# A change to a kernel

A Trainium2 kernel in Tile. Each change is traced through the code before it is run; then its result is given, and at the end why.

## The inputs

From the reference program:

~~~python
D_MODEL = 1024
BATCH = 1
SEQ = 1024
DEPTH = 1
GLA_HEADS = 4
GLA_DK = 64
GLA_DV = 128
GLA_RANK = 16
GLA_GATE_TEMP = 16.0
GLA_CHUNK = 64
GLA_WIDTH = GLA_HEADS * GLA_DV
DIFF_HEADS = 4
DIFF_DH = 64
DIFF_DV = 2 * DIFF_DH
DIFF_WIDTH = DIFF_HEADS * DIFF_DV
Q_BLOCK = 128
MIX_WIDTH = GLA_WIDTH + DIFF_WIDTH
REL_BUCKETS = 32
REL_MAX_DIST = 128
D_FF = 2816
CONV_WIDTH = 3
N_MOD = 6
EPS = 1e-6
IN_SIZES = (
    GLA_HEADS * GLA_DK,
    GLA_HEADS * GLA_DK,
    GLA_WIDTH,
    GLA_WIDTH,
    GLA_RANK,
    GLA_RANK,
    DIFF_HEADS * 2 * DIFF_DH,
    DIFF_HEADS * 2 * DIFF_DH,
    DIFF_WIDTH,
)
IN_TOTAL = sum(IN_SIZES)
kernel_name = "hymba_gla_diffattn_convffn_encoder"
_first_inputs = setup_inputs
_narrow_inputs = setup_inputs
~~~

The reference program's inputs, by name, type and shape:

~~~text
x: float32 [1, 1024, 1024]
c: float32 [1, 1024]
positions: int32 [1, 1024]
w_ada: float32 [1, 1024, 6144]
b_ada: float32 [1, 6144]
attn_norm_w: float32 [1, 1024]
w_in: float32 [1, 1024, 3104]
gla_dec_w_fwd: float32 [1, 16, 256]
gla_dec_b_fwd: float32 [1, 256]
gla_dec_w_bwd: float32 [1, 16, 256]
gla_dec_b_bwd: float32 [1, 256]
gla_norm_w: float32 [1, 512]
diff_lambda_q1: float32 [1, 64]
diff_lambda_k1: float32 [1, 64]
diff_lambda_q2: float32 [1, 64]
diff_lambda_k2: float32 [1, 64]
diff_norm_w: float32 [1, 128]
rel_bias_table: float32 [32, 4]
w_out: float32 [1, 1024, 1024]
ffn_norm_w: float32 [1, 1024]
w_up: float32 [1, 1024, 5632]
conv_w: float32 [1, 3, 5632]
conv_b: float32 [1, 5632]
w_down: float32 [1, 2816, 1024]
final_norm_w: float32 [1024]
~~~

## The kernel

This version passes the check below. Parts that the changes do not touch are left out, as marked.

~~~python
from contextlib import ExitStack
import concourse.bass as bass
import concourse.tile as tile
from concourse import mybir
from concourse.masks import make_identity
from concourse._compat import with_exitstack
F32 = mybir.dt.float32
F32R = mybir.dt.float32r
I32 = mybir.dt.int32
AF = mybir.ActivationFunctionType
ALU = mybir.AluOpType
AX = mybir.AxisListType
PSUM = bass.MemoryType.PSUM
P = 128
L = 1024
D = 1024
KT = D // P
NTT = L // P
TH = 512
GH = 4
DK = 64
DV = 128
# ... lines 23 to 31 left out
LAM_INIT = 0.2
INV_SQRT = 0.125
TEMP = 16.0
OFF_QG, OFF_KG, OFF_VG, OFF_RG = 0, 256, 512, 1024
OFF_LRF = 1536
OFF_QD, OFF_KD, OFF_VD = 1568, 2080, 2592
NREL = 2 * L - 1
PITCH = 2 * L
FAST_HEAD = P * (PITCH + 1) + PITCH
GEN0 = DH_HEADS * FAST_HEAD
GEN_BLK = P * PITCH
# ... lines 43 to 48 left out
    for _ in gen:
        pass
class Filler:
    def __init__(self, gens):
        self.gens = list(gens)
    def step(self, n=1):
        while n > 0 and self.gens:
            try:
                next(self.gens[0])
# ... lines 58 to 64 left out
def hymba_kernel(ctx, tc, ins, bounds, out):
    nc = tc.nc
    V, S, G, T = nc.vector, nc.scalar, nc.gpsimd, nc.tensor
    x = ins["x"][0]
    w_ada = ins["w_ada"][0]
    w_in = ins["w_in"][0]
# ... lines 71 to 73 left out
    cp = ctx.enter_context(tc.tile_pool(name="cp", bufs=1))
    sp = ctx.enter_context(tc.tile_pool(name="sp", bufs=2))
    pp = ctx.enter_context(tc.tile_pool(name="pp", bufs=1, space=PSUM))
    hp = ctx.enter_context(tc.tile_pool(name="hp", bufs=1))
    sk_t = tc.dram_tile([SK_SIZE], F32, name="sk")
    o_d = tc.dram_tile([2, 2, 2 * GH, P, TH], F32, name="o_d")
    lr_d = tc.dram_tile([64, L], F32, name="lr_d")
    gqk_d = tc.dram_tile([2, 2, P, L], F32, name="gqk_d")
    g2_d = tc.dram_tile([GH, 2, P, L], F32, name="g2_d")
    v_d = tc.dram_tile([GH, P, NTT, P], F32, name="v_d")
# ... lines 84 to 87 left out
    x1_d = tc.dram_tile([NTT, P, D], F32, name="x1_d")
    g_d = tc.dram_tile([NFT, P, L], F32, name="g_d")
    N_BIG, NW, N_SCR = 38, 6, {"half": 5, "sum": 4, "c1": 1}
    PAIR = [P, 2, TH]
    def big(name, dt=F32, shape=None, tag="big"):
        return hp.tile(shape or [P, L], dt, name=name, tag="big", bufs=N_BIG)
    def half(name, dt=F32, shape=None, tag="half"):
        return sp.tile(shape or [P, TH], dt, name=name, tag=tag, bufs=N_SCR[tag])
    def raw_tile(name, shape=None):
        return big(f"raw_{name}", F32, shape or [P, 4, 256])
    def w_tile(name, which, shape):
        return sp.tile(shape, F32R, name=f"w{which}_{name}", tag=f"w{which}", bufs=NW)
    def mm_ps(name, shape=None, tag="mm"):
        return pp.tile(shape or [P, TH], F32, name=name, tag=tag, bufs=2)
    def s_ps(name):
        return pp.tile([P, L], F32, name=name, tag="S", bufs=2)
    def small(name, n=1, bufs=4):
        return sp.tile([P, n], F32, name=name, tag=name.rstrip("0123456789_"), bufs=bufs)
    tsl = lambda i: slice(i * TH, (i + 1) * TH)
    psl = lambda i: slice(i * P, (i + 1) * P)
    F, B = slice(0, DK), slice(DK, P)
    ident = cp.tile([P, P], F32, name="ident")
    make_identity(nc, ident)
    inv_dv = cp.tile([P, P], F32, name="inv_dv")
    G.memset(inv_dv, 1.0 / DV)
    eps_c = cp.tile([P, 1], F32, name="eps_c")
    G.memset(eps_c, EPS)
    one_c = cp.tile([P, 1], F32, name="one_c")
    G.memset(one_c, 1.0)
    NPOS = 93
    pos_t = half("pos_t")
    n_pos = iter(range(10))
    def pos_tile(dt):
        n = next(n_pos)
        return pos_t[0:NPOS, 16 * n:16 * n + 11].bitcast(dt)
    pos_a, pos_b = pos_tile(I32), pos_tile(I32)
    posr = ins["positions"]
    nc.sync.dma_start(out=pos_a, in_=posr[0, 0:L - 1].rearrange("(p n) -> p n", n=11))
    nc.sync.dma_start(out=pos_b, in_=posr[0, 1:L].rearrange("(p n) -> p n", n=11))
    rows1 = half("rows1")[0:64, 0:P]
    vec = lambda ap: ap.rearrange("(n p) -> n p", p=P)
    S.dma_start(out=rows1[0:8], in_=vec(ins["c"][0]))
# ... lines 130 to 135 stand in the diff
    def load_ada(part, jj, tile_of, qs=(0, 1)):
        t = []
        for q in qs:
            w = tile_of(f"wada{part}_{jj}_{q}")
            nc.sync.dma_start(
                out=w,
                in_=w_ada[tsl(q), part * D + jj * 256: part * D + (jj + 1) * 256]
                .rearrange("(k p) n -> p k n", p=P))
            t.append(w)
# ... lines 145 to 151 stand in the diff
        hi_f = pos_tile(F32)
        lo_f = pos_tile(F32)
        V.tensor_scalar(out=part_i, in0=src, scalar1=16, scalar2=None, op0=ALU.arith_shift_right)
        V.tensor_copy(out=hi_f, in_=part_i)
        V.tensor_scalar(out=part_i, in0=src, scalar1=65535, scalar2=None, op0=ALU.bitwise_and)
        V.tensor_copy(out=lo_f, in_=part_i)
        hi_lo.append((hi_f, lo_f))
    dpos = pos_tile(F32)
    dlo = pos_tile(F32)
    V.tensor_tensor(out=dpos, in0=hi_lo[1][0], in1=hi_lo[0][0], op=ALU.subtract)
    V.tensor_tensor(out=dlo, in0=hi_lo[1][1], in1=hi_lo[0][1], op=ALU.subtract)
    V.scalar_tensor_tensor(out=dpos, in0=dpos, scalar=65536.0, in1=dlo, op0=ALU.mult, op1=ALU.add)
    V.tensor_scalar(out=dlo, in0=dpos, scalar1=1.0, scalar2=None, op0=ALU.not_equal)
    nmis = cp.tile([NPOS, 1], F32, name="nmis")
    V.tensor_reduce(out=nmis, in_=dlo, axis=AX.X, op=ALU.max)
    mis_ps = mm_ps("mis_ps")
    T.matmul(mis_ps[0:1, 0:1], nmis, one_c[0:NPOS], start=True, stop=True)
    flag_f = cp.tile([1, 1], F32, name="flag_f")
    V.tensor_scalar(out=flag_f, in0=mis_ps[0:1, 0:1], scalar1=0.5, scalar2=None, op0=ALU.is_gt)
    flag_i = cp.tile([1, 1], I32, name="flag_i")
    V.tensor_copy(out=flag_i, in_=flag_f)
    gen = nc.values_load(flag_i[0:1, 0:1], min_val=0, max_val=1,
                         skip_runtime_bounds_check_because="the flag is the 0 or 1 of a comparison")
    tab_in = ins["rel_bias_table"]
# ... lines 176 to 186 stand in the diff
    V.tensor_copy(out=cols, in_=cps[:, 0:64])
    attn_w, b_ada = cols[:, 8:16], cols[:, 16:64]
    silc = cp.tile([P, 8], F32, name="silc")
    S.activation(silc, cols[:, 0:8], AF.Exp, scale=-1.0)
    V.tensor_scalar(out=silc, in0=silc, scalar1=1.0, scalar2=None, op0=ALU.add)
    V.reciprocal(out=silc, in_=silc)
    V.tensor_tensor(out=silc, in0=silc, in1=cols[:, 0:8], op=ALU.mult)
    modc = cp.tile([P, 48], F32, name="modc")
# ... lines 195 to 205 stand in the diff
            if k == 0:
                V.tensor_scalar(out=acc, in0=w, scalar1=silc[:, 0:1], scalar2=None, op0=ALU.mult)
# ... lines 208 to 224 stand in the diff
        tile_ = load(*halves[0])
        yield
        last = None
        for n, (part, jj, q) in enumerate(halves):
            now = tile_
            if n + 1 < len(halves):
                tile_ = load(*halves[n + 1])
            if q == 0:
# ... lines 233 to 242 stand in the diff
            nc.sync.dma_start(out=t, in_=w_ada[tsl(q), part * D + b * P:part * D + (b + 1) * P]
                              .rearrange("(k p) n -> p k n", p=P))
            return t
        pieces = [(b, q) for b in range(KT) for q in range(2)]
        tile_ = load(*pieces[0])
        for n, (b, q) in enumerate(pieces):
            yield
# ... lines 250 to 252 left out
            if q == 0:
                acc = sp.tile([P, P], F32, name=f"acc{part}_{b}", tag="acc", bufs=2)
            ada_half(acc, q, now)
            if q == 1:
                ps = mm_ps(f"ada_ps{part}_{b}")
                T.matmul(ps[:, 0:1], acc, one_c, start=True, stop=True)
                c = part * 8 + b
                V.tensor_tensor(out=modc[:, c:c + 1], in0=ps[:, 0:1], in1=b_ada[:, c:c + 1], op=ALU.add)
    def gate_row(part, row):
        for j in range(KT):
            ps = mm_ps(f"gate_ps{part}_{j}")
            c = part * 8 + j
            T.matmul(ps[:, 0:P], modc[:, c:c + 1].to_broadcast([P, P]), ident, start=True, stop=True)
            S.copy(out=row[:, psl(j)], in_=ps[:, 0:P])
        return row
    def rstd_of(src, name, junk=None):
        if junk is None:
            junk = big(f"junk_{name}")
        ss = small(f"ss_{name}")
        S.activation(junk, src, AF.Square, accum_out=ss)
        lv = small(f"lv_{name}")
        S.activation(lv, ss, AF.Ln, scale=1.0 / D, bias=eps_c)
        rs = small(f"rs_{name}")
        S.activation(rs, lv, AF.Exp, scale=-0.5)
        return rs, junk
# ... lines 278 to 287 stand in the diff
        if i % 2 == 0:
            cb[(blk, i // 2)] = [big(f"{blk}_{c}{i}", F32R, PAIR) for c in ("hi", "lo")]
        hi, lo = cb[(blk, i // 2)]
        split(hi[:, i % 2, :], lo[:, i % 2, :], src, eng)
    def sums_1(cb, i, b11, b12, eng):
        t1 = half(f"t1_{i}")
        V.tensor_tensor(out=t1, in0=b12, in1=b11, op=ALU.subtract)
        put(cb, "t1", i, t1, eng)
    def sums_2(cb, i, b11, b12, b21, b22, engs):
        V.tensor_tensor(out=b12, in0=b22, in1=b12, op=ALU.subtract)
        put(cb, "t3", i, b12, engs[0])
        V.tensor_tensor(out=b11, in0=b12, in1=b11, op=ALU.add)
        put(cb, "t2", i, b11, engs[1])
        V.tensor_tensor(out=b21, in0=b21, in1=b11, op=ALU.subtract)
        put(cb, "t4", i, b21, engs[2])
    tags = {"n": 0, "of": ("mm", "ao")}
    def strassen(cb, a, name, dst, done, nat=False):
        shape = [P, 2, 256] if nat else [P, TH]
        tps = range(2 if nat else 1)
        def block(src, n):
            res = []
            for c in tps:
                hi, lo = [w_tile(f"{name}{n}_{c}", x, [P, 2, 256] if nat else [P, 4, P]) for x in ("hi", "lo")]
                split(hi, lo, src[:, 2 * c:2 * c + 2, :] if nat else src, G)
                res.append((hi, lo))
            return res
        def prod(w, b, tp, n):
            tag = tags["of"][tags["n"] % len(tags["of"])]
            tags["n"] += 1
            ps = mm_ps(f"st_{name}{n}_{tp}", shape, tag)
            if not nat:
                hi, lo = w[0]
                for i in range(4):
                    bh, bl = cb[(b, i // 2)]
                    mm3(ps, hi[:, i, :], lo[:, i, :], bh[:, i % 2, :], bl[:, i % 2, :], i == 0, i == 3)
                return ps
            for e in range(2):
                for i in range(4):
                    bh, bl = cb[(b, i // 2)]
                    hi, lo = w[i // 2]
                    ts = psl(2 * tp + e)
                    mm3(ps[:, e, :], bh[:, i % 2, ts], bl[:, i % 2, ts], hi[:, i % 2, :], lo[:, i % 2, :],
                        i == 0, i == 3)
            return ps
        add = lambda o, p, q: V.tensor_tensor(out=o, in0=p, in1=q, op=ALU.add)
        sub = lambda o, p, q: V.tensor_tensor(out=o, in0=p, in1=q, op=ALU.subtract)
        def put_out(b, th, tp, p, q):
            o = dst(b, th, tp)
            add(o, p, q)
            done(b, th, tp, o)
        (a11, a12), (a21, a22) = a
        s1, s2 = [[half(f"s{i}_{name}_{tp}", F32, shape, "sum") for tp in tps] for i in range(2)]
        w = block(a11, 1)
        for tp in tps:
            S.copy(out=s1[tp], in_=prod(w, "b11", tp, 1))
            yield
        w = block(a12, 2)
        for tp in tps:
            put_out(0, 0, tp, prod(w, "b21", tp, 2), s1[tp])
            yield
        c1 = big(f"c1_{name}", F32, [P, 4, 256]) if nat else half(f"c1_{name}", F32, [P, 4, P], "c1")
        add(c1, a21, a22)
        sub(a21, a11, a21)
        sub(a11, c1, a11)
        w = block(a11, 6)
        sub(a12, a12, a11)
        for tp in tps:
            add(s1[tp], prod(w, "t2", tp, 6), s1[tp])
            yield
        w = block(a21, 7)
        for tp in tps:
            add(s2[tp], prod(w, "t3", tp, 7), s1[tp])
            yield
        w = block(c1, 5)
        for tp in tps:
            p5 = prod(w, "t1", tp, 5)
            put_out(1, 1, tp, p5, s2[tp])
            add(s1[tp], p5, s1[tp])
            yield
        w = block(a22, 4)
        for tp in tps:
            put_out(1, 0, tp, prod(w, "t4", tp, 4), s2[tp])
            yield
        w = block(a12, 3)
        for tp in tps:
            put_out(0, 1, tp, prod(w, "b22", tp, 3), s1[tp])
            yield
    def w_chunks(pieces, name, row=None):
        raw = raw_tile(name)
# ... lines 377 to 380 left out
        for c in range(2):
            hi = w_tile(f"{name}_{c}", "hi", [P, 2, 256])
            lo = w_tile(f"{name}_{c}", "lo", [P, 2, 256])
            split(hi[:, :, 0:n], lo[:, :, 0:n], raw[:, 2 * c:2 * c + 2, 0:n], G)
            res.append((hi, lo))
        return res
    def rows_load(ap, name):
        raw = raw_tile(name, [P, 2, TH])
        nc.sync.dma_start(out=raw, in_=ap.rearrange("(k p) n -> p k n", p=P))
        return raw
    def rows_split(raw, row, name, mul_eng):
        res = []
        for i in range(2):
            hi = w_tile(f"{name}_{i}", "hi", [P, TH])
            lo = w_tile(f"{name}_{i}", "lo", [P, TH])
            mul_eng.tensor_tensor(out=raw[:, i, :], in0=raw[:, i, :], in1=row, op=ALU.mult)
            split(hi, lo, raw[:, i, :], G)
            res.append((hi, lo))
        return res
    def w_in_half(ranges, q, name):
        return w_chunks([(o, w_in[tsl(q), c0:c0 + n].rearrange("(k p) n -> p k n", p=P))
                         for o, c0, n in ranges], f"{name}_{q}")
    def w_in_unit(ranges, name):
        return w_in_half(ranges, 0, name) + w_in_half(ranges, 1, name)
    def wk(chunks, k):
        hi, lo = chunks[k // 2]
        return hi[:, k % 2, :], lo[:, k % 2, :]
    def mm3(ps, wh, wl, rh, rl, first, last):
        T.matmul(ps, wh, rh, start=first, stop=False)
        T.matmul(ps, wh, rl, start=False, stop=False)
        T.matmul(ps, wl, rh, start=False, stop=last)
    GQK = lambda pr: [(0, OFF_QG + pr * P, P), (P, OFF_KG + pr * P, P)]
    def xn_in_place(t):
        junk = half(f"sqx{t}").bitcast(mybir.dt.bfloat16)
        rs, _ = rstd_of(xt[t], f"xa{t}", junk)
        V.tensor_scalar(out=xt[t], in0=xt[t], scalar1=rs, scalar2=None, op0=ALU.mult)
    hb = {}
    hf = {}
    def blk(j, th):
        return f"b{j // 4 + 1}{th + 1}"
# ... lines 421 to 453 stand in the diff
    bnd = cp.tile([2 * BUCKETS, 2], F32, name="bnd")
    def load_smalls():
        for rs_, nm in ((slice(0, 8), "ffn_norm_w"), (slice(8, 12), "gla_norm_w"), (slice(12, 13), "diff_norm_w")):
            nc.sync.dma_start(out=rows2[rs_], in_=vec(ins[nm][0]))
        for i, nm in enumerate(("gla_dec_b_fwd", "gla_dec_b_bwd")):
            nc.sync.dma_start(out=rows2[13:17, i * DK:(i + 1) * DK], in_=ins[nm][0].rearrange("(h d) -> h d", d=DK))
        for i, nm in enumerate(("diff_lambda_q1", "diff_lambda_k1", "diff_lambda_q2", "diff_lambda_k2")):
            nc.sync.dma_start(out=lam_r[:, i, :], in_=ins[nm])
# ... lines 462 to 514 stand in the diff
        S.copy(out=tabs, in_=tabr.unsqueeze(2).to_broadcast([2 * BUCKETS, DH_HEADS, P]))
        lo_sl = slice(BUCKETS, 2 * BUCKETS)
        V.tensor_tensor(out=tabs[lo_sl],
                        in0=tabr[lo_sl].unsqueeze(2).to_broadcast([BUCKETS, DH_HEADS, P]),
                        in1=tabs[lo_sl].bitcast(F32), op=ALU.subtract)
        oh = []
        for c in range(2):
# ... lines 522 to 530 left out
            oh.append(o)
        for h in range(DH_HEADS):
            for c in range(2):
                tb = big(f"tb{h}_{c}")
                ps = s_ps(f"tb_ps{h}_{c}")
                for n in range(2):
                    T.matmul(ps[:, tsl(n)], tabs[:, h, :], oh[c][0:64, tsl(n)], start=True, stop=True)
                S.copy(out=tb, in_=ps)
                w = L if c == 0 else L - 1
                base = h * FAST_HEAD + c * L
                dst = sk_t[base:base + P * (PITCH + 1)].rearrange("(p r) -> p r", r=PITCH + 1)[:, 0:w]
                nc.sync.dma_start(out=dst, in_=tb[:, 0:w])
    def load_bias(h, qb):
        t = big(f"bias{h}_{qb}")
        f_off = h * FAST_HEAD + (L - 1) - P * qb
        g_off = GEN0 + (h * NTT + qb) * GEN_BLK
        off = nc.s_assert_within(f_off + gen * (g_off - f_off), 0, SK_SIZE - GEN_BLK,
                                 skip_runtime_bounds_check_because="both offsets are constants of the shapes")
# ... lines 549 to 568 stand in the diff
            if cols[0][1] == P:
                raw = raw_tile(f"{name}_{q}")
                halves = [raw[:, :, 0:P], raw[:, :, P:2 * P]]
            else:
                halves = [raw_tile(f"{name}_{q}{b}") for b in range(2)]
            for b, (c0, n) in enumerate(cols):
                nc.sync.dma_start(out=halves[b], in_=w_in[tsl(q), c0:c0 + n].rearrange("(k p) n -> p k n", p=P))
                a[b][q] = halves[b]
        return a
    def gen_gqk(pr):
        def done(b, th, tp, o):
            nc.sync.dma_start(out=gqk_d[b, pr, :, tsl(th)], in_=o)
        a = w_in_blocks([(OFF_QG + pr * P, P), (OFF_KG + pr * P, P)], f"gqk{pr}")
        return lambda: strassen(hb, a, f"gqk{pr}", lambda b, th, tp: half(f"gqk{pr}_{b}_{th}"), done)
    def gen_qk(h):
        def done(b, th, tp, u):
            hi = half(f"qk_hi{h}_{b}_{th}", F32R)
            lo = u.bitcast(F32R)
            if b == 0:
                S.activation(hi, u, AF.Copy, scale=-INV_SQRT)
                V.scalar_tensor_tensor(out=lo, in0=u, scalar=-INV_SQRT, in1=hi.bitcast(F32),
                                       op0=ALU.mult, op1=ALU.subtract)
            else:
                split(hi, lo, u, V)
            for c, t in enumerate((hi, lo)):
                src = t.bitcast(F32)
                if b == 1:
                    nc.sync.dma_start(out=k_d[h, :, c * DK:(c + 1) * DK, tsl(th)], in_=src)
                    continue
                for sw in range(2):
                    p0 = (c ^ sw) * DK
                    nc.sync.dma_start(out=q_d[h, sw::2, p0:p0 + DK, tsl(th)], in_=src)
        a = w_in_blocks([(OFF_QD + h * P, P), (OFF_KD + h * P, P)], f"qk{h}")
        return lambda: strassen(hb, a, f"qk{h}", lambda b, th, tp: half(f"qk_u{h}_{b}_{th}"), done)
    def gen_gr(pr):
        def done(b, th, tp, u):
            r = half(f"gr{pr}_{b}_{th}")
            S.activation(r, u, AF.Abs)
            S.activation(r, r, AF.Exp, scale=-1.0)
            S.activation(r, r, AF.Ln, bias=one_c)
            V.scalar_tensor_tensor(out=r, in0=u, scalar=0.0, in1=r, op0=ALU.min, op1=ALU.subtract)
            S.activation(r, r, AF.Exp)
            G.tensor_tensor(out=r, in0=r, in1=u, op=ALU.mult)
            nc.sync.dma_start(out=r_d[2 * pr + b, :, tsl(th)], in_=r)
        a = w_in_blocks([(OFF_RG + pr * 256, P), (OFF_RG + pr * 256 + P, P)], f"gr{pr}")
        return lambda: strassen(hb, a, f"gr{pr}", lambda b, th, tp: half(f"gr_u{pr}_{b}_{th}"), done)
    def gen_v(off, name, done):
        a = w_in_blocks([(off, 256), (off + 256, 256)], name)
        return lambda: strassen(hb, a, name, lambda b, th, tp: half(f"{name}_{b}_{th}_{tp}", F32, [P, 2, 256]), done, True)
    def gv_done(b, th, tp, o):
        t0 = 4 * th + 2 * tp
        for i in range(2):
            nc.sync.dma_start(out=v_d[2 * b + i, :, t0:t0 + 2, :], in_=o[:, :, psl(i)])
# ... lines 622 to 625 left out
    def load_vd(pr):
        vd[pr] = [big(f"vd{pr}_{g}", shape=[P, 4, 256]) for g in range(2)]
        for g in range(2):
            nc.sync.dma_start(out=vd[pr][g], in_=vd_d[pr, g])
# ... lines 630 to 643 left out
    def att_probs(h, qb):
        q4 = q_of.pop((h, qb))[:, :, psl(qb % 2)]
        bias = b_of.pop((h, qb))
        pr, zs = [], []
# ... lines 648 to 661 left out
    def att_T(h, qb, on_pool):
        pr, zs = pend_p.pop((h, qb))
        f = small(f"rb_{h}_{qb}")
        V.reciprocal(out=f, in_=zs[1])
        V.scalar_tensor_tensor(out=f, in0=zs[0], scalar=nlam, in1=f, op0=ALU.mult, op1=ALU.mult)
# ... lines 667 to 674 left out
            ps = mm_ps(f"aT_ps{h}_{qb}_{g}", [P, 4, P], "ao")
# ... lines 676 to 682 left out
        V.reciprocal(out=r0, in_=zs[0])
# ... lines 684 to 688 left out
        th, i = qb // 4, qb % 4
        if i == 0:
            o_of[(h, th)] = (half(f"on{h}_{th}", shape=[P, 4, P], tag="sum"), small(f"oss_{h}_{th}", 4, 2))
        on, ss = o_of[(h, th)]
        aT, r0 = aT_of.pop((h, qb))
        o_ps = mm_ps(f"o{h}_{qb}", [P, P], "ao")
        for k in range(KT):
            T.matmul(o_ps, aT[:, k, :], vd[h // 2][k // 4][:, k % 4, psl(h % 2)], start=(k == 0), stop=(k == KT - 1))
        V.tensor_scalar(out=on[:, i, :], in0=o_ps, scalar1=r0, scalar2=None, op0=ALU.mult)
# ... lines 698 to 703 left out
        S.activation(ss, ss, AF.Ln, scale=1.0 / DIFF_DV, bias=eps_c)
        S.activation(ss, ss, AF.Exp, scale=-0.5)
        G.tensor_tensor(out=on, in0=on, in1=ss.unsqueeze(2).to_broadcast([P, 4, P]), op=ALU.mult)
# ... lines 707 to 710 left out
        h, th, on = fin_o.pop()
        ps = mm_ps(f"oT_ps{h}_{th}", [P, 4, P], "ao")
# ... lines 713 to 723 left out
        S.activation(hi, ps, AF.Copy, scale=dw08)
        V.scalar_tensor_tensor(out=lo, in0=ps, scalar=dw08, in1=hi.bitcast(F32), op0=ALU.mult, op1=ALU.subtract)
# ... lines 726 to 732 left out
    def gla_decay_consts():
# ... lines 734 to 744 left out
        lr = big("lrT")[0:64]
        nc.sync.dma_start(out=lr, in_=lr_d)
        return dec, rmask.rearrange("p n c -> p (n c)"), lr
    def gen_gla_pre(h, gdc):
        dec, rm, lr = gdc
        pr, hh = h // 2, h % 2
# ... lines 751 to 755 left out
        S.activation(la, z, AF.Identity, bias=dec_b[:, h:h + 1])
        S.activation(ab, la, AF.Abs)
        S.activation(ab, ab, AF.Exp, scale=-1.0)
        S.activation(ab, ab, AF.Ln, bias=one_c)
        V.tensor_scalar(out=la, in0=la, scalar1=0.0, scalar2=None, op0=ALU.min)
        G.tensor_tensor(out=la, in0=la, in1=ab, op=ALU.subtract)
        yield
        V.tensor_tensor_scan(out=ab[F], data0=rm[F], data1=la[F], initial=0.0, op0=ALU.mult, op1=ALU.add)
        V.tensor_tensor_scan(out=ab[B, ::-1], data0=rm[B, ::-1], data1=la[B, ::-1], initial=0.0,
                             op0=ALU.mult, op1=ALU.add)
        S.activation(la, ab, AF.Exp, scale=1.0 / TEMP)
        S.activation(ab, ab, AF.Exp, scale=-1.0 / TEMP)
        eqv = la.rearrange("p (n c) -> p n c", c=CH)
        V.tensor_copy(out=dc_all[F, h, :], in_=eqv[F, :, CH - 1])
        V.tensor_copy(out=dc_all[B, h, :], in_=eqv[B, :, 0])
        V.tensor_copy(out=dc_sh[F, h, 1:NCH], in_=dc_all[F, h, 0:NCH - 1])
        V.tensor_copy(out=dc_sh[B, h, 0:NCH - 1], in_=dc_all[B, h, 1:NCH])
# ... lines 773 to 787 left out
        G.affine_select(out=mf_f, in_=mf_f, pattern=[[1, P]], base=0, channel_multiplier=-1,
                        compare_op=ALU.is_ge, fill=0.0)
        G.memset(mf_f[F, DK:P], 0.0)
        G.affine_select(out=mb_f, in_=mb_f, pattern=[[-1, P]], base=-1, channel_multiplier=1,
                        compare_op=ALU.is_ge, fill=0.0)
# ... lines 793 to 795 left out
        V.tensor_copy(out=mf, in_=mf_f)
        V.tensor_copy(out=mb, in_=mb_f)
# ... lines 798 to 800 left out
    def gla_tile(what, h, shape=None):
        return big(f"g{what}{h}", F32, shape)
    gla_of = {}
    def gen_gla_state(h):
        k2, vt, q2 = gla_tile("k", h), gla_tile("v", h, [P, NTT, P]), gla_tile("q", h)
# ... lines 806 to 813 left out
        G.tensor_tensor(out=q3.rearrange("p (n c) -> p n c", c=CH), in0=q2.rearrange("p (n c) -> p n c", c=CH),
                        in1=dc_sh[:, h, :].unsqueeze(2).to_broadcast([P, NCH, CH]), op=ALU.mult)
# ... lines 816 to 838 left out
        slot = lambda half_, n: st[n % 2][half_, n // 2, :]
# ... lines 840 to 853 left out
    def gen_gla_out(h, gmc):
        mf, mb, att2 = gmc
        k2, vt, q2, q3, st = gla_of.pop(h)
        r_t = gla_tile("r", h)
        nc.sync.dma_start(out=r_t, in_=r_d[h])
        def scores(th):
            pf = mm_ps(f"pf{h}_{th}", [P, 4, P])
            pb = mm_ps(f"pb{h}_{th}", [P, 4, P])
            for i in range(4):
                cs = psl(4 * th + i)
                T.matmul(pf[:, i, :], k2[F, cs], q2[F, cs], start=True, stop=True)
            for i in range(4):
                cs = psl(4 * th + i)
                T.matmul(pb[:, i, :], k2[B, cs], q2[B, cs], start=True, stop=True)
            V.copy_predicated(att2, mf.unsqueeze(1).to_broadcast([P, 4, P]), pf)
            V.copy_predicated(att2, mb.unsqueeze(1).to_broadcast([P, 4, P]), pb)
        def values(th):
            o_ps = mm_ps(f"go{h}_{th}")
            for i in range(4):
                tt = 4 * th + i
                T.matmul(o_ps[:, psl(i)], vt[:, tt, :], att2[:, i, :], start=True, stop=False)
                for e in range(2):
                    n = 2 * tt + e
                    T.matmul(o_ps[:, i * P + e * CH:i * P + (e + 1) * CH], st[n % 2][:, n // 2, :],
                             q3[:, n * CH:(n + 1) * CH], start=False, stop=(e == 1))
            o = half(f"go{h}_{th}")
            S.copy(out=o, in_=o_ps)
            sq = half(f"gsq{h}_{th}")
            S.activation(sq, o, AF.Square)
            return o, sq
        def norm(th, o, sq):
            ms = mm_ps(f"ms{h}_{th}")
            T.matmul(ms, inv_dv, sq, start=True, stop=True)
            S.activation(sq, ms, AF.Ln, bias=eps_c)
            S.activation(sq, sq, AF.Exp, scale=-0.5)
            V.scalar_tensor_tensor(out=o, in0=o, scalar=gla_w[:, h:h + 1], in1=sq, op0=ALU.mult, op1=ALU.mult)
            G.tensor_tensor(out=o, in0=o, in1=r_t[:, tsl(th)], op=ALU.mult)
            hi = half(f"ohi{h}_{th}", F32R)
            lo = o.bitcast(F32R)
            split(hi, lo, o, G)
# ... lines 894 to 906 left out
    def gen_conv():
        rr = ins["conv_w"][0].rearrange("t (f p) -> (t f) p", p=P)
        cb = ins["conv_b"][0].rearrange("(f p) -> f p", p=P)
        rows3 = [half(f"rows3_{i}")[0:88, 0:P] for i in range(2)]
# ... lines 911 to 915 left out
        for i in range(2):
            ps = mm_ps(f"cw_ps{i}")
            T.transpose(ps[:, 0:88], rows3[i], ident[0:88, 0:88])
            V.tensor_copy(out=cw[:, 88 * i:88 * (i + 1)], in_=ps[:, 0:88])
        yield
    cw = cp.tile([P, 176], F32, name="cw")
# ... lines 922 to 926 left out
    ada = Filler([gen_ada([(part, jj) for part in (2, 4, 3) for jj in range(4)]), gen_conv()])
    gqk = lambda pr: (lambda: gen_gqk(pr))
    qk = lambda h: (lambda: gen_qk(h))
    gr = lambda pr: (lambda: gen_gr(pr))
    v_ = lambda off, name, done: (lambda: gen_v(off, name, done))
    U = {"gqk1": gqk(1), "qk0": qk(0), "qk1": qk(1), "qk2": qk(2), "qk3": qk(3), "gr0": gr(0), "gr1": gr(1),
         "vd": v_(OFF_VD, "vd", vd_done), "gv": v_(OFF_VG, "gv", gv_done)}
    ORD = "gqk1 qk0 qk1 qk2 vd gv qk3 gr0 gr1".split()
    SIDE = {"qk0": (pre, .6), "qk1": (pre, .6), "qk2": (pre, .6), "vd": (pre, .4), "gv": (ada, .75), "qk3": (ada, .75),
            "gr0": (ada, .75), "gr1": (ada, .75)}
    units = [(U[u],) + SIDE.get(u, (None, None)) for u in ORD]
    def first_loads():
# ... lines 939 to 945 stand in the diff
            if i == (9 if ORD[n] in ("vd", "gv") else 2):
# ... lines 947 to 952 stand in the diff
    pre.drain()
    ada.drain()
    V.scalar_tensor_tensor(out=a_ff, in0=modc[:, 32:40], scalar=1.0, in1=ffn_w, op0=ALU.add, op1=ALU.mult)
    gmc = gla_mask_consts()
    def att_seq(seq, side):
        for i in range(len(seq) + 1):
            if i + 1 < len(seq):
# ... lines 960 to 968 left out
    def gen_wout(th):
        oh_tile = lambda n: big(n, F32R, PAIR)
        ts = range(4 * th, 4 * th + 4)
        parts = [(ks, d) for ks in WO_KS[th] for d in range(2)]
        def load(ks, d):
            return [rows_load(w_out[k * P:(k + 2) * P, tsl(d)], f"wo{th}_{d}_{k}") for k in ks]
        raws = load(*parts[0])
        x1 = {}
        for t in ts:
            x1[t] = big(f"x1_{t}")
            nc.sync.dma_start(out=x1[t], in_=x[psl(t), :])
        yield
        xn4 = []
        for n, (ks, d) in enumerate(parts):
# ... lines 983 to 992 left out
            for c, k in enumerate(ks):
                wo[k], wo[k + 1] = rows_split(raws[c], g_a[0][:, tsl(d)], f"wo{th}_{d}_{k}", V)
# ... lines 995 to 997 left out
            for t in ts:
                ps = mm_ps(f"wo_ps{d}_{ks[0]}_{t}")
                for k in ks:
                    for i in range(2):
                        hi, lo = wo[k + i]
                        mm3(ps, oT[(k, 0)][:, i, psl(t % 4)], oT[(k, 1)][:, i, psl(t % 4)],
                            hi, lo, k + i == ks[0], k + i == ks[-1] + 1)
                V.tensor_tensor(out=x1[t][:, tsl(d)], in0=x1[t][:, tsl(d)], in1=ps, op=ALU.add)
                if n + 1 == len(parts):
                    nc.sync.dma_start(out=x1_d[t], in_=x1[t])
                    junk = half(f"sqf{t}").bitcast(mybir.dt.bfloat16)
                    rs, _ = rstd_of(x1[t], f"f{t}", junk)
                    V.tensor_scalar(out=x1[t], in0=x1[t], scalar1=rs, scalar2=None, op0=ALU.mult)
                    xn4.append(x1[t])
                yield
        tag = lambda j: "mm" if th == 0 else "ao"
        if th == 0:
            for j in range(KT):
                if j % 2 == 0:
                    h2f[j // 2] = big(f"h2f{j}", F32, PAIR)
                f = h2f[j // 2][:, j % 2, :]
                f32_block(xn4, j, a_ff, sh_ff, f, f"h2{th}", tag(j))
                put(h2b, f"b{j // 4 + 1}1", j % 4, f, G if j % 2 else V)
# ... lines 1021 to 1023 left out
        for i in range(KT // 2):
            b12, b22 = half(f"b12_{i}"), half(f"b22_{i}")
            f32_block(xn4, i, a_ff, sh_ff, b12, f"h2{th}", tag(0))
            f32_block(xn4, i + 4, a_ff, sh_ff, b22, f"h2{th}", tag(1))
# ... lines 1028 to 1089 left out
        V.tensor_tensor(out=tt[0], in0=tt[0], in1=tt[1], op=ALU.mult)
# ... lines 1091 to 1122 left out
        at = lambda b: blks[(b, q)][:, 0:n, :]
# ... lines 1124 to 1130 left out
            hi, lo = [w_tile(f"d{p}_{q}_{i}", x, [P, TH]) for x in ("hi", "lo")]
# ... lines 1132 to 1141 left out
                prods[p] = [mm_ps(f"d{p}_{t}", tag=("mm", "ao")[t // 2]) for t in range(4)]
# ... lines 1143 to 1167 left out
        junk = sp.tile([P, TH], mybir.dt.bfloat16, name=f"acc_sq{t}_{d}", tag="acc", bufs=2)
# ... lines 1169 to 1223 left out
    X0, X1 = 4, 3
# ... lines 1225 to 1257 left out
def general_bias(tc, big, cp, posr, tab_in, sk_t):
    nc = tc.nc
    V = nc.vector
# ... lines 1261 to 1267 left out
    V.tensor_scalar(out=tabb, in0=tabb, scalar1=-1.0, scalar2=None, op0=ALU.mult)
    def parts(src, i, hf, lf):
        V.tensor_scalar(out=i, in0=src, scalar1=16, scalar2=None, op0=ALU.arith_shift_right)
        V.tensor_copy(out=hf, in_=i)
        V.tensor_scalar(out=i, in0=src, scalar1=65535, scalar2=None, op0=ALU.bitwise_and)
        V.tensor_copy(out=lf, in_=i)
    kh, kl, lo, hi, w = [big(f"gb_{n}") for n in ("kh", "kl", "lo", "hi", "w")]
# ... lines 1275 to 1280 left out
    for qb in range(NTT):
        V.tensor_scalar(out=lo, in0=kl, scalar1=ql[:, qb:qb + 1], scalar2=None, op0=ALU.subtract)
        V.tensor_scalar(out=hi, in0=kh, scalar1=qh[:, qb:qb + 1], scalar2=None, op0=ALU.subtract)
        V.tensor_scalar(out=w, in0=lo, scalar1=0.0, scalar2=None, op0=ALU.is_lt)
        V.scalar_tensor_tensor(out=lo, in0=w, scalar=65536.0, in1=lo, op0=ALU.mult, op1=ALU.add)
        V.tensor_tensor(out=hi, in0=hi, in1=w, op=ALU.subtract)
        V.tensor_scalar(out=w, in0=hi, scalar1=32767.5, scalar2=None, op0=ALU.is_gt)
        V.scalar_tensor_tensor(out=hi, in0=w, scalar=-65536.0, in1=hi, op0=ALU.mult, op1=ALU.add)
        V.tensor_scalar(out=w, in0=hi, scalar1=-32768.5, scalar2=None, op0=ALU.is_lt)
        V.scalar_tensor_tensor(out=hi, in0=w, scalar=65536.0, in1=hi, op0=ALU.mult, op1=ALU.add)
        V.scalar_tensor_tensor(out=hi, in0=hi, scalar=65536.0, in1=lo, op0=ALU.mult, op1=ALU.add)
# ... lines 1292 to 1298 left out
        for h in range(DH_HEADS):
            base = GEN0 + (h * NTT + qb) * GEN_BLK
            dst = sk_t[base:base + GEN_BLK].rearrange("(p r) -> p r", r=PITCH)[:, 0:L]
# ... lines 1302 to 1335 left out
~~~

## The check

Each version is built for the chip and then run in the instruction-level simulator with its race detector on. The run must end, and the outputs must be finite and agree with the reference within bounds. A version can fail by a data race, a semaphore race, a deadlock, NaN or inf, wrong values, a read of memory that it has not written, or a refusal by the build. The simulator fills memory that was never written with NaN and refuses most reads of bytes that still belong to an earlier tile. Tile gives a tile its slot at its first write; tiles of one tag take their slots in the order in which the code first writes them, while other ready work may be reordered; a deadlock over slots is found when the kernel is built.

## Change 1, to the kernel above

~~~diff
--- before.py
+++ after.py
@@ -130,6 +130,7 @@
     S.dma_start(out=rows1[8:16], in_=vec(ins["attn_norm_w"][0]))
     S.dma_start(out=rows1[16:64], in_=vec(ins["b_ada"][0]))
     xt = [None] * NTT
+    NX0 = 4
     def load_x(t):
         xt[t] = big(f"x{t}")
         nc.sync.dma_start(out=xt[t], in_=x[psl(t), :])
@@ -145,7 +146,8 @@
         return t
     ada_tile = lambda n: big(n, shape=[P, 4, 256])
     ada_tiles = {}
-    ada_tiles[(1, 0)] = load_ada(1, 0, ada_tile)
+    for t in range(NX0):
+        load_x(t)
     hi_lo = []
     for nm, src in (("a", pos_a), ("b", pos_b)):
         part_i = pos_tile(I32)
@@ -176,11 +178,13 @@
     with tc.If(gen) as _:
         general_bias(tc, big, cp, posr, tab_in, sk_t)
     S.preload_act_table_set("natural_log_exp_and_others")
-    in_order = tc.manual_schedule(engines={mybir.EngineType.SP})
+    FIRST = (mybir.EngineType.DVE,)
+    in_order = tc.manual_schedule(engines={mybir.EngineType.SP, mybir.EngineType.PE, mybir.EngineType.DVE, mybir.EngineType.Activation, mybir.EngineType.Pool})
     in_order.__enter__()
-    ada_tiles[(0, 0)] = load_ada(0, 0, ada_tile)
-    for t in range(4):
+    for t in range(NX0, 4):
         load_x(t)
+    for part in (1, 0):
+        ada_tiles[(part, 0)] = load_ada(part, 0, ada_tile)
     cols = cp.tile([P, 64], F32, name="cols")
     cps = mm_ps("cols_ps")
     T.transpose(cps[:, 0:64], rows1, ident[0:64, 0:64])
@@ -195,11 +199,6 @@
     a_at = cp.tile([P, KT], F32, name="a_at")
     a_ff = cp.tile([P, KT], F32, name="a_ff")
     sh_at, sh_ff = modc[:, 0:8], modc[:, 24:32]
-    def ada_acc(part, jj, tiles):
-        acc = sp.tile([P, 256], F32, name=f"acc{part}_{jj}", tag="acc", bufs=2)
-        for q in range(2):
-            ada_half(acc, q, tiles[q])
-        return acc
     def ada_half(acc, q, tile_):
         for k in range(4 * q, 4 * q + 4):
             w = tile_[:, k % 4, :]
@@ -208,17 +207,14 @@
             else:
                 V.scalar_tensor_tensor(out=acc, in0=w, scalar=silc[:, k:k + 1], in1=acc,
                                        op0=ALU.mult, op1=ALU.add)
-    def ada_cols(part, jj, tiles, acc, tag):
-        ps = mm_ps(f"ada_ps{part}_{jj}", tag=tag)
-        for b in range(2):
-            if acc is None:
-                for k in range(KT):
-                    T.matmul(ps[:, b:b + 1], tiles[k // 4][:, k % 4, psl(b)], silc[:, k:k + 1],
-                             start=(k == 0), stop=(k == KT - 1))
-            else:
-                T.matmul(ps[:, b:b + 1], acc[:, psl(b)], one_c, start=True, stop=True)
-        c0 = part * 8 + 2 * jj
-        V.tensor_tensor(out=modc[:, c0:c0 + 2], in0=ps[:, 0:2], in1=b_ada[:, c0:c0 + 2], op=ALU.add)
+    def ada_cols(jj, accs):
+        ps = mm_ps(f"ada_ps{accs[0][0]}_{jj}")
+        for n, (part, acc) in enumerate(accs):
+            for b in range(2):
+                T.matmul(ps[:, 2 * n + b:2 * n + b + 1], acc[:, psl(b)], one_c, start=True, stop=True)
+        for n, (part, acc) in enumerate(accs):
+            c0 = part * 8 + 2 * jj
+            V.tensor_tensor(out=modc[:, c0:c0 + 2], in0=ps[:, 2 * n:2 * n + 2], in1=b_ada[:, c0:c0 + 2], op=ALU.add)
     def gen_ada(items):
         halves = [(part, jj, q) for part, jj in items for q in range(2)]
         load = lambda part, jj, q: load_ada(part, jj, raw_tile, (q,))[0]
@@ -233,10 +229,10 @@
                 acc = sp.tile([P, 256], F32, name=f"acc{part}_{jj}", tag="acc", bufs=2)
             ada_half(acc, q, now)
             if q == 0 and last is not None:
-                ada_cols(*last, "mm")
-            last = (part, jj, None, acc)
+                ada_cols(*last)
+            last = (jj, [(part, acc)])
             yield
-        ada_cols(*last, "mm")
+        ada_cols(*last)
     def gen_ada_late(part):
         def load(b, q):
             t = half(f"wada{part}_{b}_{q}", F32, [P, 4, P])
@@ -278,10 +274,13 @@
     def split(dst_hi, dst_lo, src, lo_eng):
         S.copy(out=dst_hi, in_=src)
         lo_eng.tensor_tensor(out=dst_lo, in0=src, in1=dst_hi.bitcast(F32), op=ALU.subtract)
-    def f32_block(xn4, j, a_col, sh_col, dst, name, tag):
+    def f32_block(xn4, j, a_col, sh_col, dst, name, tag, on_s=False):
         ps = mm_ps(f"{name}_ps{j}", tag=tag)
         for i in range(4):
             T.transpose(ps[:, psl(i)], xn4[i][:, psl(j)], ident)
+        if on_s:
+            S.activation(dst, ps, AF.Identity, scale=a_col[:, j:j + 1], bias=sh_col[:, j:j + 1])
+            return
         V.tensor_scalar(out=dst, in0=ps, scalar1=a_col[:, j:j + 1], scalar2=sh_col[:, j:j + 1],
                         op0=ALU.mult, op1=ALU.add)
     def put(cb, blk, i, src, eng):
@@ -421,33 +420,39 @@
     def h_of(j, th):
         hi, lo = hb[(blk(j, th), j % 4 // 2)]
         return hi[:, j % 2, :], lo[:, j % 2, :]
-    def h_blocks(jj):
-        ada_cols(1, jj, ada_tiles[(1, jj)], None, "ao")
-        ada_cols(0, jj, None, ada_acc(0, jj, ada_tiles[(0, jj)]), "ao")
+    acc01 = {}
+    def ada_piece(jj, part, q):
+        if q == 0:
+            acc01[(part, jj)] = sp.tile([P, 256], F32, name=f"acc{part}_{jj}", tag="acc", bufs=2)
+        ada_half(acc01[(part, jj)], q, ada_tiles[(part, jj)][q])
+    def ada_01(jj):
+        ada_cols(jj, [(part, acc01[(part, jj)]) for part in (1, 0)])
         js = slice(2 * jj, 2 * jj + 2)
         V.scalar_tensor_tensor(out=a_at[:, js], in0=modc[:, 8 + 2 * jj:10 + 2 * jj], scalar=1.0,
                                in1=attn_w[:, js], op0=ALU.add, op1=ALU.mult)
-        for th in range(2):
-            if jj == 0 and th == 1:
-                for t in range(4, NTT):
-                    xn_in_place(t)
-            f = big(f"hf{jj}_{th}", F32, PAIR)
-            for j in (2 * jj, 2 * jj + 1):
-                hf[(j, th)] = f[:, j % 2, :]
-                f32_block(xt[4 * th:4 * th + 4], j, a_at, sh_at, f[:, j % 2, :], f"h{th}", "mm")
-                put(hb, blk(j, th), j % 4, f[:, j % 2, :], G)
+    def h_blocks(jj, th):
+        f = big(f"hf{jj}_{th}", F32, PAIR)
+        for j in (2 * jj, 2 * jj + 1):
+            hf[(j, th)] = f[:, j % 2, :]
+            f32_block(xt[4 * th:4 * th + 4], j, a_at, sh_at, f[:, j % 2, :], f"h{th}", "mm", True)
+        for j in (2 * jj, 2 * jj + 1):
+            put(hb, blk(j, th), j % 4, f[:, j % 2, :], G)
+    def h_sums(jj):
         for i in (2 * jj % 4, 2 * jj % 4 + 1):
             if jj < 2:
                 sums_1(hb, i, hf[(i, 0)], hf[(i, 1)], V)
             else:
                 sums_2(hb, i, hf[(i, 0)], hf[(i, 1)], hf[(i + 4, 0)], hf[(i + 4, 1)], (V, G, V))
     JJ = (0, 2, 1, 3)
-    def g0_blocks(jj):
+    SEQ = "X0 X1 X2 X3 Q0 C0 b0 W0 R0 X4 X5 X6 X7 g0 c0 Q1 C1 b1 W1 k0 c1 s0 g1 Q2 C2 b2 k1 c2 s1 g2 Q3 C3 b3 k2 c3 s2 g3 k3 s3"
+    def g0_blocks(jj, th):
         for j in (2 * jj, 2 * jj + 1):
             hi, lo = wk(g0, j)
-            for th in range(2):
-                for m in range(2):
-                    mm3(g0_ps[m][:, tsl(th)], hi[:, psl(m)], lo[:, psl(m)], *h_of(j, th), j == 0, j == KT - 1)
+            for m in range(2):
+                mm3(g0_ps[m][:, tsl(th)], hi[:, psl(m)], lo[:, psl(m)], *h_of(j, th), j == 0, j == KT - 1)
+            for c in range(2):
+                T.matmul(lr_ps[th][0:64], wl[:, j, :], h_of(j, th)[c], start=(j == 0 and c == 0),
+                         stop=(j == KT - 1 and c == 1))
     rows2 = half("rows2")[0:17, 0:P]
     lam_r = half("lam_r", F32, [P, 4, DK], "sum")[0:1]
     tabr = cp.tile([2 * BUCKETS, DH_HEADS], F32, name="tabr")
@@ -462,53 +467,6 @@
         for i in range(2):
             nc.sync.dma_start(out=tabr[i * BUCKETS:(i + 1) * BUCKETS], in_=tab_in)
         nc.sync.dma_start(out=bnd, in_=bounds)
-    for t in range(4):
-        xn_in_place(t)
-    for t in range(4, NTT):
-        load_x(t)
-    g0 = w_in_half(GQK(0), 0, "gqk0")
-    g0_ps = [s_ps(f"gqk0_ps{m}") for m in range(2)]
-    for n in range(1, 4):
-        jj = JJ[n]
-        for part in (1, 0):
-            ada_tiles[(part, jj)] = load_ada(part, jj, ada_tile)
-        if n == 3:
-            load_smalls()
-        h_blocks(JJ[n - 1])
-        if n == 1:
-            g0 += w_in_half(GQK(0), 1, "gqk0")
-        if n > 1:
-            g0_blocks(JJ[n - 2])
-    h_blocks(JJ[3])
-    wl = big("wlr", F32R, [P, KT, 64])
-    raw_lr = raw_tile("lr", [P, KT, 32])
-    nc.sync.dma_start(out=raw_lr, in_=w_in[:, OFF_LRF:OFF_LRF + 32].rearrange("(k p) n -> p k n", p=P))
-    split(wl[:, :, 0:32], wl[:, :, 32:64], raw_lr, V)
-    g0_blocks(JJ[2])
-    g0_blocks(JJ[3])
-    lr_ps = [mm_ps(f"lr_ps{th}") for th in range(2)]
-    for th in range(2):
-        for j in range(KT):
-            for c in range(2):
-                T.matmul(lr_ps[th][0:64], wl[:, j, :], h_of(j, th)[c], start=(j == 0 and c == 0),
-                         stop=(j == KT - 1 and c == 1))
-    in_order.__exit__(None, None, None)
-    def evac_gqk(ps, pr, which, th):
-        o = half(f"gqk{pr}_{which}_{th}")
-        S.copy(out=o, in_=ps)
-        nc.sync.dma_start(out=gqk_d[which, pr, :, tsl(th)], in_=o)
-    for th in range(2):
-        o = half(f"lr{th}")
-        S.copy(out=o[0:64], in_=lr_ps[th][0:64])
-        nc.sync.dma_start(out=lr_d[:, tsl(th)], in_=o[0:64])
-    for m in range(2):
-        for th in range(2):
-            evac_gqk(g0_ps[m][:, tsl(th)], 0, m, th)
-    cols2 = cp.tile([P, 17], F32, name="cols2")
-    cps = mm_ps("cols2_ps")
-    T.transpose(cps[:, 0:17], rows2, ident[0:17, 0:17])
-    V.tensor_copy(out=cols2, in_=cps[:, 0:17])
-    ffn_w, gla_w, diff_w, dec_b = cols2[:, 0:8], cols2[:, 8:12], cols2[:, 12:13], cols2[:, 13:17]
     def bias_tables():
         tabs = half("tabs", F32R, [P, DH_HEADS, P])[0:2 * BUCKETS]
         V.tensor_scalar(out=tabr, in0=tabr, scalar1=-1.0, scalar2=None, op0=ALU.mult)
@@ -549,20 +507,6 @@
         src = sk_t[bass.ds(off, GEN_BLK)].rearrange("(p r) -> p r", r=PITCH)[:, 0:L]
         nc.sync.dma_start(out=t, in_=src)
         return t
-    lam_p = half("lam_p", F32, [P, 2, DK], "sum")[0:1]
-    V.tensor_tensor(out=lam_p, in0=lam_r[:, 0::2, :], in1=lam_r[:, 1::2, :], op=ALU.mult)
-    lam_s = cp.tile([1, 2], F32, name="lam_s")
-    V.tensor_reduce(out=lam_s, in_=lam_p, axis=AX.X, op=ALU.add)
-    S.activation(lam_s, lam_s, AF.Exp)
-    lam_v = cp.tile([1, 1], F32, name="lam_v")
-    V.scalar_tensor_tensor(out=lam_v, in0=lam_s[:, 0:1], scalar=LAM_INIT, in1=lam_s[:, 1:2],
-                           op0=ALU.add, op1=ALU.subtract)
-    lam_ps = mm_ps("lam_ps")
-    T.matmul(lam_ps[:, 0:1], inv_dv[0:1, :], lam_v, start=True, stop=True)
-    nlam = cp.tile([P, 1], F32, name="nlam")
-    V.tensor_scalar(out=nlam, in0=lam_ps[:, 0:1], scalar1=-float(DV), scalar2=None, op0=ALU.mult)
-    dw08 = cp.tile([P, 1], F32, name="dw08")
-    V.tensor_scalar(out=dw08, in0=diff_w, scalar1=1.0 - LAM_INIT, scalar2=None, op0=ALU.mult)
     def w_in_blocks(cols, name):
         a = [[None, None], [None, None]]
         for q in range(2):
@@ -939,7 +883,87 @@
         load_vd(0)
         load_k(0)
         att_load(0, 0)
+    g0_raw = [raw_tile(f"gqk0_{q}") for q in range(2)]
+    def g0_load(q):
+        for o, c0, n in GQK(0):
+            nc.sync.dma_start(out=g0_raw[q][:, :, o:o + n], in_=w_in[tsl(q), c0:c0 + n].rearrange("(k p) n -> p k n", p=P))
+    def g0_split(q):
+        for c in range(2):
+            hi, lo = [w_tile(f"gqk0_{q}_{c}", x, [P, 2, 256]) for x in ("hi", "lo")]
+            split(hi, lo, g0_raw[q][:, 2 * c:2 * c + 2, :], G)
+            g0.append((hi, lo))
+    g0 = []
+    raw_lr = raw_tile("lr", [P, KT, 32])
+    wl = big("wlr", F32R, [P, KT, 64])
+    g0_load(0)
+    nc.sync.dma_start(out=raw_lr, in_=w_in[:, OFF_LRF:OFF_LRF + 32].rearrange("(k p) n -> p k n", p=P))
+    for t in range(4, NTT):
+        load_x(t)
+    for n in range(1, 4):
+        if n == 2:
+            g0_load(1)
+        for part in (1, 0):
+            ada_tiles[(part, JJ[n])] = load_ada(part, JJ[n], ada_tile)
     nxt = units[0][0]()
+    load_smalls()
+    g0_ps = [s_ps(f"gqk0_ps{m}") for m in range(2)]
+    lr_ps = [mm_ps(f"lr_ps{th}", tag="ao") for th in range(2)]
+    for what in SEQ.split():
+        do, n = what[0], int(what[1])
+        jj = JJ[n % 4]
+        if do == "X":
+            xn_in_place(n)
+        elif do == "Q":
+            for part in (1, 0):
+                for q in range(2):
+                    ada_piece(jj, part, q)
+        elif do == "C":
+            ada_01(jj)
+        elif do in "bc":
+            h_blocks(jj, "bc".index(do))
+        elif do == "s":
+            h_sums(jj)
+        elif do == "W":
+            g0_split(n)
+        elif do == "R":
+            split(wl[:, :, 0:32], wl[:, :, 32:64], raw_lr, V)
+        else:
+            g0_blocks(jj, "gk".index(do))
+    def evac_gqk(ps, pr, which, th):
+        o = half(f"gqk{pr}_{which}_{th}")
+        S.copy(out=o, in_=ps)
+        nc.sync.dma_start(out=gqk_d[which, pr, :, tsl(th)], in_=o)
+    in_order.__exit__(None, None, None)
+    behind = ExitStack()
+    for eng in FIRST:
+        last = next(i for i in reversed(nc.cur_bb.bb.instructions) if i.engine == eng)
+        behind.enter_context(tc.issue_after(last))
+    for th in range(2):
+        o = half(f"lr{th}")
+        S.copy(out=o[0:64], in_=lr_ps[th][0:64])
+        nc.sync.dma_start(out=lr_d[:, tsl(th)], in_=o[0:64])
+    for m in range(2):
+        for th in range(2):
+            evac_gqk(g0_ps[m][:, tsl(th)], 0, m, th)
+    cols2 = cp.tile([P, 17], F32, name="cols2")
+    cps = mm_ps("cols2_ps")
+    T.transpose(cps[:, 0:17], rows2, ident[0:17, 0:17])
+    V.tensor_copy(out=cols2, in_=cps[:, 0:17])
+    ffn_w, gla_w, diff_w, dec_b = cols2[:, 0:8], cols2[:, 8:12], cols2[:, 12:13], cols2[:, 13:17]
+    lam_p = half("lam_p", F32, [P, 2, DK], "sum")[0:1]
+    V.tensor_tensor(out=lam_p, in0=lam_r[:, 0::2, :], in1=lam_r[:, 1::2, :], op=ALU.mult)
+    lam_s = cp.tile([1, 2], F32, name="lam_s")
+    V.tensor_reduce(out=lam_s, in_=lam_p, axis=AX.X, op=ALU.add)
+    S.activation(lam_s, lam_s, AF.Exp)
+    lam_v = cp.tile([1, 1], F32, name="lam_v")
+    V.scalar_tensor_tensor(out=lam_v, in0=lam_s[:, 0:1], scalar=LAM_INIT, in1=lam_s[:, 1:2],
+                           op0=ALU.add, op1=ALU.subtract)
+    lam_ps = mm_ps("lam_ps")
+    T.matmul(lam_ps[:, 0:1], inv_dv[0:1, :], lam_v, start=True, stop=True)
+    nlam = cp.tile([P, 1], F32, name="nlam")
+    V.tensor_scalar(out=nlam, in0=lam_ps[:, 0:1], scalar1=-float(DV), scalar2=None, op0=ALU.mult)
+    dw08 = cp.tile([P, 1], F32, name="dw08")
+    V.tensor_scalar(out=dw08, in0=diff_w, scalar1=1.0 - LAM_INIT, scalar2=None, op0=ALU.mult)
     for n, (_, beside, steps) in enumerate(units):
         run = nxt()
         for i, _ in enumerate(run):
@@ -947,6 +971,8 @@
                 after = units[n + 1][0]() if n + 1 < len(units) else first_loads()
             if n == 0 and i == 3:
                 bias_tables()
+            if n == 1 and i == 2:
+                behind.close()
             if beside is not None:
                 beside.step(int((i + 1) * steps + 1e-6) - int(i * steps + 1e-6))
         nxt = after
~~~

### Trace

1. Hunks in order.
 - NX0=4. `load_x(0..3)` moves ahead of the position code; the early `load_ada(1,0)` leaves (tag `big`).
 - `manual_schedule` now covers SP, PE, DVE, Activation and Pool. `load_ada` for parts 1 and 0 of jj 0 follows it.
 - `ada_acc` goes. `ada_cols(jj, accs)` puts several parts in one `mm` PSUM tile, columns 2n and 2n+1. `gen_ada` callers follow.
 - `f32_block` gains `on_s`, an ACT affine out of PSUM.
 - `h_blocks` is split into `ada_piece`, `ada_01`, `h_blocks(jj, th)`, `h_sums(jj)`. `g0_blocks(jj, th)` also makes the `lr_ps` matmuls.
 - The old sequence is removed. The cols2 and lam code moves later.
 - New block: all loads first, then the walk over `SEQ`, then `issue_after` on DVE, evacuation, and `behind.close()`.

2. `ada_cols`: are the columns and operands right? For accs [(1,acc),(0,acc)], n=0 fills ps columns 0:2 and goes to modc 8+2jj; n=1 fills 2:4 and goes to modc 2jj. Each column is a single start/stop matmul, so a bit clear by a later start does no harm: nothing accumulates across them. In `gen_ada`, `last = (jj, [(part, acc)])` matches `ada_cols(*last)`.

3. `acc`, two slots: Q0 writes acc1_0 and acc0_0; C0 reads both; Q1 follows C0. Every Qn has its Cn before the next Q. The tag holds.

4. `on_s`: ACT reads PSUM fp32 and writes SBUF fp32, with [P,1] scale and bias. `Identity(scale*x+bias)` equals the old mult/add. Legal, and equal up to rounding.

5. PSUM: `S` has 2 slots of 4 KiB (4 banks), `mm` 2 banks, `ao` 2 banks, total 8. `lr_ps` holds both `ao` slots through `SEQ`, while `h_blocks` and `ada_cols` use `mm` only. Nothing in `SEQ` asks for a third `ao`. Groups: g0 (j=0,1) starts, then g1 (4,5), g2 (2,3), g3 (6,7) with stop at j=7; k the same for th=1. The halves `tsl(0)` and `tsl(1)` of a g0_ps tile are different banks, so the start in k0 clears nothing of th 0. `lr_ps` takes one bank per th. The groups are sound.

6. First reads: `wl` is written at R0, before g0. `wk(g0, j)` for j=4,5 needs g0[2], appended at W1, before k0 and g1; g0 and k0 use j=0,1, in g0[0], from W0. b1 needs x0..x3 normalised (X0..X3), c0 needs X4..X7, all earlier. s0 needs hf (0,0),(0,1),(1,0),(1,1), written by b0 and c0. s1 needs jj=0 and jj=2 in both halves, from b0, c0, b1, c1. All are defined.

7. Tag `big`: 38 slots of 4 KiB. With five engines kept in program order, can every first write get a slot from releases that precede it? Loads:
 - x0..x3: 4. ada (1,0) and (0,0), two tiles each: 8.
 - g0_raw[0]: 9. raw_lr: 10. x4..x7: 14.
 - ada for JJ[1]=2: 18. g0_raw[1]: 19. ada for JJ[2]=1: 23. ada for JJ[3]=3: 27.
 - `nxt = units[0][0]()` runs `gen_gqk(1)`, whose `w_in_blocks` with n==P loads one raw tile per q: 29. They stay live until `strassen` runs, after the sequence.
 `wl` takes its slot only at its first write in R0. All these loads fit.

8. The walk, live tiles after each piece:
 - Q0 frees 4: 25. b0: hf0_0, and b11 pair 0 hi/lo: 28. W0 frees g0_raw[0]: 27. R0 adds wl, frees raw_lr: 27.
 - c0: hf0_1 and b12 pair 0: 30. Q1 frees 4: 26. b1: hf2_0 and b21 pair 0: 29. W1 frees g0_raw[1]: 28.
 - c1: hf2_1 and b22 pair 0: 31. s0: `sums_1` puts t1 pair 0: 33. t1 itself is a `half` tile.
 - Q2 frees 4: 29. b2: hf1_0 and b11 pair 1: 32. c2: hf1_1 and b12 pair 1: 35.
 Cross-check at this point by owner: x 8, ada of jj 3 4, gqk1 raws 2, wl 1, hb 14 (five pair-0 blocks 10, two pair-1 blocks 4), hf 6. Sum 35.

9. s1 is next: jj=JJ[1]=2, so `sums_2` with i=0, then i=1. For i=0, `put(cb, "t3", i, b12, engs[0])` makes hi and lo: 37. `put(cb, "t2", ...)` makes two more: 39. `put(cb, "t4", ...)`: 41. There are 38 slots. t2 hi gets the last one, and t2 lo has none.

10. Is any of the 38 releasable before t2 lo?
 - hf0_0, hf0_1, hf2_0, hf2_1 are `PAIR` tiles holding both i=0 and i=1, so their last uses are in the i=1 call, behind the i=0 puts on DVE, ACT and Pool.
 - hf1_0 and hf1_1 are read in s2 and s3.
 - x0..x3 are read by b3's transposes and x4..x7 by c3's, both behind s1: their PSUM results are evacuated by ACT, in order behind the t4 hi copy, which also needs a slot. The `mm` tag has two banks, so PE cannot run ahead through all of them; it is pinned to program order as well.
 - ada of jj 3 is read by Q3 on DVE, which stands behind s1's t4 lo subtract on DVE.
 - hb blocks and the gqk1 raws are read by `strassen` later; wl by g2, k2, g3 and k3.
 Nothing frees ahead of t2 lo. Pool waits for a slot. ACT waits at t4 hi, DVE at t4 lo. Q3, which would release four, never comes up. That is a cycle.

11. Could a count in the passing code show the tally wrong? Before the change, `h_blocks(2)` made its sums at once: x 8, ada of jj 1 4, hb 10, hf 4 make 26, plus 6 is 32. Later, in the jj=3 block, it is x 8, hb 20, hf 2 = 30, plus hf3_0 and b21's pair, 33; x0..x3 then end, and th=1 adds 3 after that release, 32. x4..x7 end before the six sums tiles. It stays within 38, with only SP pinned. The new order adds the gqk1 raws, wl, jj 3's ada and the jj 1 blocks ahead of s1, so the difference is explained.

12. Rest, briefly. `half` has five slots: rows2 is written early and held; `sqx` and t1 rotate. `whi`/`wlo` have six, and g0 takes four. `issue_after` takes the last DVE instruction in the block, and its edges run forward. No race shows there.

13. Weighing: the slot shortage comes from fixed counts and a pinned order, so it is met on every schedule, when the kernel is built. The forecast is a deadlock over `big` slots in s1, at t2's lo tile.

Verdict before the run: it deadlocks (chance of passing: 6 in 100).

### Result

The version deadlocked.

~~~text
DeadlockException: Deadlock detected!
Tile st_gqk12_0_2194 (needed by I-2195, InstMatmult from kernel.py::408) is waiting for a slot of tag 'ao' of pool 'pp' (bufs=2); all of that tag's slots are held by lr_ps0_1598, lr_ps1_1599.
Tile t4_lo0_1960 (needed by I-1962, InstTensorTensor from kernel.py::276) is waiting for a slot of tag 'big' of pool 'hp' (bufs=38); all of that tag's slots are held by b11_hi0_1671, b11_hi2_1907, b11_lo0_1672, b11_lo2_1908, b12_hi2_1942, b12_lo2_1943, b21_hi0_1793, b21_lo0_1794, b22_hi0_1836, b22_lo0_1837, hf0_0_1658, hf0_1_1735, hf1_0_1894, hf1_1_1929, hf2_0_1780, hf2_1_1823, raw_gqk1_0_1578, raw_gqk1_1_1581, t1_hi0_1844, t1_lo0_1845, t2_hi0_1954, t2_lo0_1955, t3_hi0_1949, t3_lo0_1950, t4_hi0_1959, wada0_3_0_1574, wada0_3_1_1576, wada1_3_0_1570, wada1_3_1_1572, wlr_1540, x0_99, x1_101, x2_10 [cut]
If the tiles on a line above must be live at the same time, raise bufs= for their tag or give some of them another tag.
  line 1358, in kernel: with tile.TileContext(nc, schedule_with_timeline_sim=True) as tc:
~~~

## Trying a fix

Steps 9 and 10 found it, two tiles early: `k0` frees b12's pair 0, so `t4_lo0` is the 39th claimant of 38 `big` slots. The `ao` line follows: evacuation never frees `lr_ps`. `Q3` must release the four `wada*_3` tiles before `s1`.

~~~diff
--- before.py
+++ after.py
@@ -445,5 +445,5 @@
                 sums_2(hb, i, hf[(i, 0)], hf[(i, 1)], hf[(i + 4, 0)], hf[(i + 4, 1)], (V, G, V))
     JJ = (0, 2, 1, 3)
-    SEQ = "X0 X1 X2 X3 Q0 C0 b0 W0 R0 X4 X5 X6 X7 g0 c0 Q1 C1 b1 W1 k0 c1 s0 g1 Q2 C2 b2 k1 c2 s1 g2 Q3 C3 b3 k2 c3 s2 g3 k3 s3"
+    SEQ = "X0 X1 X2 X3 Q0 C0 b0 W0 R0 X4 X5 X6 X7 g0 c0 Q1 C1 b1 W1 k0 c1 s0 g1 Q2 C2 b2 k1 c2 Q3 s1 g2 C3 b3 k2 c3 s2 g3 k3 s3"
     def g0_blocks(jj, th):
         for j in (2 * jj, 2 * jj + 1):
~~~

With Q3 first, 33 live `big` tiles fall to 29, and the six of `s1` make 35. Later, b3 stays within 34 and s3 within 35, both under 38. Both `acc` slots are free because C2 precedes Q3, and C3 still precedes b3. The `ao` wait should clear once `lr_ps` is evacuated. The remaining risk is a fault after the sequence, in the unpinned units or in left-out lines. Chance of passing: 83 in 100.

The patched version passed the check.

The run confirms that `Q3` ahead of `s1` removes the shortage; the patched version was not run on a chip. It cures the fault: three `big` slots stay spare at the peak of `s1`. "`Q3` must release" is too strong: one slot was missing, so another release ahead of `t4_lo0` would serve. The patch gives up the old place of `Q3`, behind `s1` and `g2`. The `issue_after` edges, another place that might be mended, stand untouched.

## Why change 1 failed

A pinned order needs, at each first write, a slot that is still free or is released by work that can run before it. When s1 starts, 33 are held, 12 of them b11 pairs 0 and 1, b12 pair 1, b21, b22 and t1 pair 0; six more make 39. Before the change each `h_blocks(jj)` read its own `ada_tiles` ahead of its sums, only SP was pinned, and the gqk1 raws were loaded after the walk.

The edges of `issue_after` close another way out. Every DVE instruction of unit 0's `strassen` up to `behind.close()` waits for the last pinned one, behind s1. `raw_gqk1_0` holds a11 and a21 and is released only after `sub(a21, a11, a21)`, `sub(a11, c1, a11)`, `sub(a12, a12, a11)` and blocks 6 and 7. Those subtractions wait for s1, and s1 for a slot. Without the edges that release could likely come early enough. The patch needs no such release.

On a chip. The build stops while the instructions are being ordered, so no program exists and nothing reaches a chip.

The trace in hindsight. The forecast was right, by the right shortage with a wrong count. Steps 7 to 10 reached the `big` shortage in s1.
- Step 8 "Sum 35": 33, because b12 pair 0 is last read in k0 and `strassen` never reads b12. Its running figures from c1 on, and its "hb 14", are two too high for the same reason.
- Step 9 "41" and "t2 lo has none": 39, and `t4_lo0` has none.
- Step 10 "Nothing frees ahead of t2 lo", "Pool waits for a slot" and "ACT waits at t4 hi": b12 pair 0 had gone, and `t2_lo0` and `t4_hi0` hold slots. Its line that `strassen` reads the hb blocks later does not hold for b12, which only k0 and k2 read.
- Step 13 "at t2's lo tile": it should be t4's lo tile. Its "met on every schedule" probably rests on the DVE edges too, which the step leaves out.

Step 12 dismissed `issue_after` with "its edges run forward", missing the edges that kept `raw_gqk1_0` held. The patched version keeps those edges and passes, because `Q3` frees its four tiles ahead of `s1`.

To carry over. Where `issue_after` holds later work behind a pinned sequence, check whether that held work would release a tile whose slot the sequence needs, and count each tile only up to its last reader.
